# A change to a kernel

A Trainium2 kernel in raw Bass. Each change is traced through the code before it is run; then its result is given, and at the end why.

## The inputs

From the reference program:

~~~python
D_MODEL = 2048
BATCH = 1
SEQ = 256
DEPTH = 2
MIX_WIDTH = D_MODEL
HEAD_DIM = 128
ATTN_WIDTH = MIX_WIDTH // 2
N_HEADS = ATTN_WIDTH // HEAD_DIM
POOL_WIDTH = MIX_WIDTH - ATTN_WIDTH
POOL_WINDOWS = (2, 4, 8, 16)
N_POOL_GROUPS = len(POOL_WINDOWS)
POOL_GROUP = POOL_WIDTH // N_POOL_GROUPS
IN_WIDTH = 3 * ATTN_WIDTH + POOL_WIDTH
DILATED_CONFIGS = ((128, 1), (512, 4), (2048, 16))
Q_BLOCK = 64
ROPE_DIM = HEAD_DIM // 4
ROPE_THETA = 500000.0
D_FF = 4 * D_MODEL
EPS = 1e-6
NEG_BIG = -1e30
kernel_name = "hybrid_dilated_attn_multiscale_pool_encoder"
_drawn_inputs = setup_inputs
def setup_inputs(seed: int = 0) -> dict:
    key = jax.random.key(seed)
    ks = jax.random.split(key, 16)
    f32 = jnp.float32
    def gain(k, n):
        return 1.0 + 0.05 * jax.random.normal(k, (DEPTH, n), f32)
    x = jax.random.normal(ks[0], (BATCH, SEQ, D_MODEL), f32)
    positions = jnp.broadcast_to(jnp.arange(SEQ, dtype=jnp.int32), (BATCH, SEQ))
    return {
        "x": x,
        "positions": positions,
        "g_mix_pre": gain(ks[1], D_MODEL),
        "w_in": jax.random.normal(ks[2], (DEPTH, D_MODEL, IN_WIDTH), f32) * D_MODEL ** -0.5,
        "g_attn_out": gain(ks[3], ATTN_WIDTH),
        "w_pool": jax.random.normal(ks[4], (DEPTH, N_POOL_GROUPS, POOL_GROUP, POOL_GROUP), f32) * POOL_GROUP ** -0.5,
        "pool_scale": 1.0 + 0.1 * jax.random.normal(ks[5], (DEPTH, POOL_WIDTH), f32),
        "g_pool_out": gain(ks[6], POOL_WIDTH),
        "w_out": jax.random.normal(ks[7], (DEPTH, MIX_WIDTH, D_MODEL), f32) * MIX_WIDTH ** -0.5,
        "g_mix_post": gain(ks[8], D_MODEL),
        "g_ffn_pre": gain(ks[9], D_MODEL),
        "w_up": jax.random.normal(ks[10], (DEPTH, D_MODEL, D_FF), f32) * D_MODEL ** -0.5,
        "w_down": jax.random.normal(ks[11], (DEPTH, D_FF, D_MODEL), f32) * D_FF ** -0.5,
        "g_ffn_post": gain(ks[12], D_MODEL),
    }
def setup_inputs(seed=0):
    import zlib
    import numpy as np
    out = dict(_drawn_inputs(seed))
    spreads = {}
    factors = {}
    for name, (base, spread) in spreads.items():
        noise = np.random.default_rng([zlib.crc32(name.encode()), seed]).standard_normal(out[name].shape)
        drawn = base * np.exp(spread * noise) if base else spread * noise
        out[name] = __import__('jax').numpy.asarray(drawn.astype(out[name].dtype))
    for name, factor in factors.items():
        out[name] = (out[name] * factor).astype(out[name].dtype)
    return out
~~~

## The kernel

This version passes the check below. Parts that the changes do not touch are left out, as marked.

~~~python
import numpy as np
import concourse.bass as bass
from concourse import mybir
F32 = mybir.dt.float32
F32R = mybir.dt.float32r
I32 = mybir.dt.int32
ALU = mybir.AluOpType
ACT = mybir.ActivationFunctionType
AX = mybir.AxisListType
P = 128
D = 2048
SEQ = 256
DEPTH = 2
T = SEQ // P
# ... lines 15 to 17 left out
GROUP = HALF_W // len(WINDOWS)
D_FF = 4 * D
ROPE = 32
# ... lines 21 to 23 left out
CH = 512
KT = D // P
PAIRS = 4
FF_GROUPS = D_FF // D
UNITS_A = 8
CHUNKS = D // CH
HU_B1 = 2 * UNITS_A
HU_B2 = HU_B1 + CHUNKS
HU_F = HU_B2 + CHUNKS
HU_GROUP = 4 * CHUNKS
HU_LAYER = HU_F + FF_GROUPS * HU_GROUP
ACC_B1 = UNITS_A
ACC_B2 = ACC_B1 + CHUNKS
ACC_F = ACC_B2 + CHUNKS
ACC_LAYER = ACC_F + FF_GROUPS * 2 * CHUNKS
TB_Y = 4
# ... lines 40 to 46 stand in the diff
XG_LAYER = 24
SQ_Y = 8
SQ_B2 = 10
SQ_H2 = 18
SQ_F = 26
SQ_LAYER = 34
RS_X1, RS_P, RS_A, RS_POST1, RS_X2, RS_POST2 = 0, 2, 3, 4, 6, 8
RS_LAYER = 10
COL_X1, COL_P, COL_A, COL_POST1, COL_X2, COL_POST2 = 0, 2, 4, 6, 8, 10
# ... lines 56 to 61 left out
BAND = P + max(WINDOWS) // 2
BAND_AT = SEQ - BAND
RING = 2 * PAIRS
RAW = PAIRS
# ... lines 66 to 70 left out
def build(nc, x_in, positions, g_mix_pre, w_in, g_attn_out, w_pool, pool_scale, g_pool_out,
          w_out, g_mix_post, g_ffn_pre, w_up, w_down, g_ffn_post, out):
    top = [((nc.sbuf_base + 31) // 32) * 32]
    def region(nbytes):
        at = top[0]
# ... lines 76 to 78 left out
    def at(name, shape, dtype, offset):
        return nc.alloc_sbuf_tensor_at(name, shape, dtype, offset=offset)
    def own(name, shape, dtype=F32):
        return at(name, shape, dtype, region(4 * int(np.prod(shape[1:]))))
    x = own("x", [P, T, D])
    raw = own("raw", [P, RAW, 2 * CH])
    w_hi = own("w_hi", [P, RING, 2 * CH], F32R)
    w_lo = own("w_lo", [P, RING, 2 * CH], F32R)
    r_h = region(2 * 4 * KT * SEQ)
    h_hi = at("h_hi", [P, KT, SEQ], F32R, r_h)
    h_lo = at("h_lo", [P, KT, SEQ], F32R, r_h + 4 * KT * SEQ)
    qk_t = at("qk_t", [P, 2, 2 * SEQ], F32, r_h)
    probs = at("probs", [P, 2, T, SEQ], F32, r_h + 4096)
    probs_t = at("probs_t", [P, 2, T, SEQ], F32, r_h + 8192)
    o_sq = at("o_sq", [P, 2 * SEQ], F32, r_h + 12288)
    o_sqsum = at("o_sqsum", [P, 2 * SEQ], F32, r_h + 14336)
    r_f = region(2 * 4 * KT * SEQ)
    f_hi = at("f_hi", [P, KT, SEQ], F32R, r_f)
    f_lo = at("f_lo", [P, KT, SEQ], F32R, r_f + 4 * KT * SEQ)
    w_pool_s = at("w_pool_s", [P, len(WINDOWS) * 2, GROUP], F32, r_f)
    scale_row = at("scale_row", [P, HALF_W], F32, r_f + 4 * KT * SEQ)
    r_acc = region(4 * T * D)
    acc = at("acc", [P, T, D], F32, r_acc)
    pooled_t = at("pooled_t", [P, 2 * len(WINDOWS), SEQ], F32, r_acc)
    tmp_i = at("tmp_i", [P, T, SEQ], I32, r_acc)
    tmp = [at(f"tmp{n}", [P, T, SEQ], F32, r_acc + 2048 * (n + 1)) for n in range(3)]
    r_qkv = region(4 * 6 * T * CH)
    assert r_qkv == r_acc + 4 * T * D
    proj = at("proj", [P, UNITS_A, T, CH], F32, r_acc + 4 * D)
    y = at("y", [P, 2, T, CH], F32, r_acc + 4 * D)
# ... lines 109 to 114 stand in the diff
    rope_tmp = at("rope_tmp", [P, 4, 4, 4, ROPE // 2], F32, r_xg)
    ident = own("ident", [P, P])
    bias = own("bias", [P, T, SEQ])
    band = own("band", [P, len(WINDOWS), T, BAND])
    rows_mix = at("rows_mix", [2 * KT, P], F32, r_f)
    rows_others = at("rows_others", [4 * KT, P], F32, r_f + 4 * P)
    gains_d = own("gains_d", [P, 2, DEPTH + 1, KT])
    gains_half = own("gains_half", [P, 2, DEPTH + 1, KT // 2])
    gain = own("gain", [P, G_LAYER])
# ... lines 124 to 130 left out
    rstd = own("rstd", [P, 12])
# ... lines 132 to 141 left out
    acc_bank = [nc.alloc_psum_tensor(f"acc_bank{t}", [P, CH], F32) for t in range(T)]
    t_bank = [nc.alloc_psum_tensor(f"t_bank{n}", [P, CH], F32) for n in range(2)]
    s_bank = [nc.alloc_psum_tensor(f"s_bank{n}", [P, CH], F32) for n in range(2)]
    o_bank = nc.alloc_psum_tensor("o_bank", [P, CH], F32)
    ssa_bank = nc.alloc_psum_tensor("ssa_bank", [P, CH], F32)
    sem = nc.alloc_semaphore
    gains_loaded, others_loaded, pos_loaded = (sem("gains_loaded"), sem("others_loaded"),
                                               sem("pos_loaded"))
    ones_made, warm_done = sem("ones_made"), sem("warm_done")
    x_loaded = [sem(f"x_loaded{n}") for n in range(3)]
    raw_loaded = [sem(f"raw_loaded{p}") for p in range(RAW)]
    pool_w_loaded, scale_loaded = sem("pool_w_loaded"), sem("scale_loaded")
    post_row_loaded = sem("post_row_loaded")
    stored = sem("stored")
    hi_made, lo_made, w_used = sem("hi_made"), sem("lo_made"), sem("w_used")
    acc_done = sem("acc_done")
    acc_free = [sem(f"acc_free{t}") for t in range(T)]
    tb_done = [sem(f"tb_done{n}") for n in range(2)]
    tb_free = [sem(f"tb_free{n}") for n in range(2)]
    x_ready, xg_ready = sem("x_ready"), sem("xg_ready")
    st_hi, st_lo = sem("st_hi"), sem("st_lo")
# ... lines 163 to 168 stand in the diff
                                                      sem("band_ready"), sem("bias_ready"))
    angle_ready, rope_table_ready = sem("angle_ready"), sem("rope_table_ready")
    pooled_done, pooled_ready, y_done, y_ready = (sem("pooled_done"), sem("pooled_ready"),
                                                  sem("y_done"), sem("y_ready"))
    rope_step = sem("rope_step")
    s_done, score_ready, max_ready = sem("s_done"), sem("score_ready"), sem("max_ready")
    exp_done, rden_ready, prob_ready = sem("exp_done"), sem("rden_ready"), sem("prob_ready")
    o_done, o_squared, o_summed = sem("o_done"), sem("o_squared"), sem("o_summed")
    ssa_done = sem("ssa_done")
    def h_cols(t):
        return slice(t * P, (t + 1) * P)
# ... lines 180 to 187 stand in the diff
        else:
            eng.wait_ge(w_used, RING + PAIRS * hu + PAIRS)
    with nc.Block() as block:
        @block.sync
        def _(sp):
            sp.dma_start(rows_mix[:, :], g_mix_pre.rearrange("l (k p) -> (l k) p", p=P)
                         ).then_inc(gains_loaded, 16)
            x_rows = x_in[0].rearrange("(t p) d -> t p d", p=P)
            sp.dma_start(x[:, 0, 0:D // 2], x_rows[0][:, 0:D // 2]).then_inc(x_loaded[0], 16)
            def load_half(w, l, row, col, hu):
                for p in range(PAIRS):
                    sp.wait_ge(lo_made, hu * PAIRS + p + 1)
                    src = w[ld(l, 1), ld(row + p * 2 * P, 2 * P), ld(col, CH)]
# ... lines 201 to 203 left out
            def load_unit(w, l, row, col, hu):
                load_half(w, l, row, col, hu)
                load_half(w, l, row + HALF_W, col, hu + 1)
            def load_post_row(g, l):
                src = g[ld(l, 1), :].to_broadcast([P, D])
                sp.dma_start(post_row[:, :], src).then_inc(post_row_loaded, 16)
            def load_group(l, g):
                hu = l * HU_LAYER + HU_F + g * HU_GROUP
                with sp.Fori(0, CHUNKS) as u:
                    load_unit(w_up, l, 0, g * D + u * CH, hu + u * 2)
                with sp.Fori(0, CHUNKS) as c:
                    load_unit(w_down, l, g * D, c * CH, hu + 2 * CHUNKS + c * 2)
            with sp.Fori(0, DEPTH) as l:
                hu = l * HU_LAYER
                with sp.Fori(0, 2) as u:
                    load_unit(w_in, l, 0, 3 * HALF_W + u * CH, hu + u * 2)
                sp.wait_ge(acc_done, l * ACC_LAYER + 1)
                sp.dma_start(w_pool_s[:, :, :],
                             w_pool[ld(l, 1)].rearrange("a g (c p) d -> p (a g c) d", p=P)
                             ).then_inc(pool_w_loaded, 16)
                sp.dma_start(scale_row[:, :], pool_scale[ld(l, 1), :].to_broadcast([P, HALF_W])
                             ).then_inc(scale_loaded, 16)
                with sp.Fori(0, 6) as u:
                    load_unit(w_in, l, 0, u * CH, hu + 4 + u * 2)
                sp.wait_ge(post_ready, T_INIT + l * 4 * CHUNKS)
                load_post_row(g_mix_post, l)
                with sp.Fori(0, CHUNKS) as c:
                    load_half(w_out, l, HALF_W, c * CH, hu + HU_B1 + c)
                with sp.Fori(0, CHUNKS) as c:
                    load_half(w_out, l, 0, c * CH, hu + HU_B2 + c)
                with sp.Fori(0, FF_GROUPS - 1) as g:
                    load_group(l, g)
                sp.wait_ge(post_ready, T_INIT + l * 4 * CHUNKS + 2 * CHUNKS)
                load_post_row(g_ffn_post, l)
                load_group(l, FF_GROUPS - 1)
            out_rows = out[0].rearrange("(t p) d -> t p d", p=P)
            for t in range(T):
                for c in range(CHUNKS):
                    sp.wait_ge(x_ready, 16 * DEPTH + t * CHUNKS + c + 1)
                    sp.dma_start(out_rows[t][:, c_cols(c)], x[:, t, c_cols(c)]).then_inc(stored, 16)
# ... lines 244 to 254 stand in the diff
                    kt = k0 + 2 * p + k
                    xh, xl = hi[:, kt, h_cols(t)], lo[:, kt, h_cols(t)]
                    wh = w_hi[:, slot, c_cols(k)]
                    wl = w_lo[:, slot, c_cols(k)]
                    pe.matmul(bank[:, :], xh, wh, start=begin and k == 0, stop=False)
                    pe.matmul(bank[:, :], xh, wl, start=False, stop=False)
                    mm = pe.matmul(bank[:, :], xl, wh, start=False, stop=end and k == 1)
                if t == 1:
# ... lines 263 to 276 stand in the diff
                    pe.wait_ge(x_ready, l * 16 + 8 * h + i + 1)
                    if i >= 2:
                        pe.wait_ge(xg_ready, l * XG_LAYER + (0, XG_H2)[h] + i - 1)
                    for j in range(4):
                        tr = pe.transpose(t_bank[i % 2][:, h_cols(j)],
                                          x[:, t, c * CH + j * P:c * CH + (j + 1) * P],
                                          ident[:, :])
                    tr.then_inc(tb_done[i % 2], 1)
            def h_first_unit(l, h):
                def before(n, p):
                    if (n, p) == (1, 1):
                        h_turns(l, h, (4, 5))
                    if (n, p) == (2, 1):
                        h_turns(l, h, (6, 7))
                    if p % 2 == 0:
                        pe.wait_ge(st_lo, XG_SLOTS + l * XG_LAYER + (0, XG_H2)[h]
                                   + 2 * n + p // 2 + 1)
                return before
            pe.sem_inc(w_used, RING)
            for n in range(2):
                pe.sem_inc(acc_free[n], 1)
            pe.wait_ge(ident_made, 2)
            pe.wait_ge(gains_loaded, 16)
            pe.transpose(s_bank[0][:, 0:2 * KT], rows_mix[:, :], ident[0:2 * KT, 0:2 * KT]
# ... lines 301 to 303 left out
            pe.transpose(s_bank[1][:, 0:4 * KT], rows_others[:, :], ident[0:4 * KT, 0:4 * KT]
                         ).then_inc(gains_turned, 1)
            h_turns(0, 0, (2, 3))
            with pe.Fori(0, DEPTH) as l:
                hu0 = l * HU_LAYER
                a0 = l * ACC_LAYER
# ... lines 310 to 313 left out
                def pooled(g):
                    if g >= 2:
                        pe.wait_ge(pooled_ready, l * 4 + g - 1)
                    for ct in range(2):
                        ch = g * GROUP + ct * P
                        src = [proj[:, ch // CH, t, ch % CH:ch % CH + P] for t in range(T)]
                        dst = s_bank[g % 2]
# ... lines 321 to 325 left out
                        mm = pe.matmul(dst[:, o + BAND:o + SEQ], src[1],
                                       band[:, g, 1, BAND - BAND_AT:BAND], start=True, stop=True)
                    mm.then_inc(pooled_done, 1)
                def pool_out(g):
# ... lines 330 to 334 left out
                    for t in range(T):
                        for ct in range(2):
                            mm = pe.matmul(s_bank[g % 2][:, t * GROUP:(t + 1) * GROUP],
                                           pooled_t[:, 2 * g + ct, h_cols(t)],
                                           w_pool_s[:, 2 * g + ct, :], start=ct == 0, stop=ct == 1)
                    mm.then_inc(y_done, 1)
                def y_turn(i):
# ... lines 342 to 348 left out
                    tr.then_inc(tb_done[i % 2], 1)
                def turn_qk(c):
                    if c == 0:
                        pe.wait_ge(rope_step, l * 12 + 12)
                    for e in range(2):
# ... lines 354 to 363 left out
                        tr.then_inc(tb_done[e], 1)
                def scores(c):
                    for e in range(2):
# ... lines 367 to 371 left out
                        for t in range(T):
                            mm = pe.matmul(s_bank[e][:, t * SEQ:(t + 1) * SEQ],
                                           qk_t[:, e, h_cols(t)], qk_t[:, e, SEQ:2 * SEQ],
                                           start=True, stop=True)
                        mm.then_inc(s_done, 1)
                def turn_probs(c):
                    for e in range(2):
# ... lines 379 to 385 left out
                        tr.then_inc(tb_done[e], 1)
                def mix_values(c):
                    if c == 0:
                        for t in range(T):
                            pe.wait_ge(acc_free[t], a0 + 8 + 1)
# ... lines 391 to 393 left out
                    for e in range(2):
                        h = 2 * c + e
                        pe.wait_ge(tb_free[e], l * 8 + 2 * c + 2)
                        for kt in range(T):
                            mm = pe.matmul(o_bank[:, e * SEQ:(e + 1) * SEQ],
                                           proj[:, 6 + h // 4, kt, h_cols(h % 4)],
                                           probs_t[:, e, kt, :], start=kt == 0, stop=kt == 1)
                    mm.then_inc(o_done, 1)
                def with_v0(n, p):
                    if (n, p) == (0, 2):
                        for t in range(T):
                            pe.wait_ge(acc_free[t], a0 + 2 + 1)
# ... lines 406 to 445 left out
                for c0 in range(0, CHUNKS, 2):
                    for t in range(T):
                        for c in (c0, c0 + 1):
                            for p in range(PAIRS):
# ... lines 450 to 453 left out
                                pair(t, p, hu0 + HU_B2 + c, c % 2, f_hi, f_lo, 0,
                                     (acc_bank, s_bank)[c % 2][t], True, True,
                                     a0 + ACC_B2 + c - min(c, 1))
                                if (c, t, p) == (0, 0, 0):
                                    pe.wait_ge(o_summed, l * 4 + 4)
                                    for tt in range(T):
                                        for e in range(2):
                                            o = e * SEQ + tt * P
                                            mm = pe.matmul(ssa_bank[:, tt:tt + 1],
                                                           o_sqsum[:, o:o + P], ones[:, :],
                                                           start=e == 0, stop=e == 1)
                                    mm.then_inc(ssa_done, 1)
                                if (c, t, p) == (2, 1, 2):
# ... lines 467 to 506 stand in the diff
                        unit(hu + HU_GROUP - 2, r + 2 * CHUNKS - 1, f_hi, f_lo, down_last)
                group(0, True, False)
                with pe.Fori(1, FF_GROUPS - 1) as g:
                    group(g, False, False)
                group(FF_GROUPS - 1, False, True)
        @block.scalar
        def _(act):
            def split_hi(hu, half, which=range(PAIRS)):
                for p in which:
                    act.wait_ge(raw_loaded[p], hu * 16 + 16)
                    act.wait_ge(w_used, hu * PAIRS + p + 1)
                    act.copy(w_hi[:, half * PAIRS + p, :], raw[:, p, :]).then_inc(hi_made, 1)
            def stationary_hi(i, dst, slot, k):
                act.wait_ge(xg_ready, i + 1)
                act.copy(dst, xg[:, slot, :].rearrange("p (k n) -> p k n", k=k)).then_inc(st_hi, 1)
            def h_chunks(l, h, which):
                for i in which:
                    t, c = i // CHUNKS, i % CHUNKS
                    stationary_hi(l * XG_LAYER + (0, XG_H2)[h] + i,
                                  h_hi[:, 4 * c:4 * c + 4, h_cols(t)], i % 2, 4)
            def h_squares(l, h, t):
                for c in range(CHUNKS):
# ... lines 529 to 532 left out
                    act.activation(junk[:, :], x[:, t, c_cols(c)], ACT.Square,
                                   accum_out=ss_x[:, t, c:c + 1]).then_inc(sq_done, 1)
            def h_first_unit(l, h, hu):
                split_hi(hu + 1, 1, (1, 2, 3))
                h_squares(l, h, 0)
                h_chunks(l, h, range(4, 8))
                h_squares(l, h, 1)
            def take_proj(l, u, t):
                act.wait_ge(rstd_ready, T + l * RS_LAYER + RS_X1 + t + 1)
                result_stands(act, t, l * ACC_LAYER + u, l * HU_LAYER + u * 2 + 1)
                act.mul(proj_out(u, t), acc_bank[t][:, :], rstd[:, COL_X1 + t:COL_X1 + t + 1]
                        ).then_inc(acc_free[t], 1)
# ... lines 545 to 549 left out
            act.copy(warm[:, :], ones[:, :]).then_inc(warm_done, 1)
# ... lines 551 to 568 left out
            with act.Fori(0, DEPTH) as l:
                hu0 = l * HU_LAYER
                a0 = l * ACC_LAYER
# ... lines 572 to 608 left out
                def take_qk(c):
                    for e in range(2):
                        act.wait_ge(tb_done[e], l * TB_LAYER + TB_QK + 2 * c + 1)
                        act.copy(qk_t[:, e, :], t_bank[e][:, :]).then_inc(tb_free[e], 1)
# ... lines 613 to 627 left out
                def take_probs_t(c):
                    for e in range(2):
                        act.wait_ge(tb_done[e], l * TB_LAYER + TB_QK + 2 * c + 2)
# ... lines 631 to 633 left out
                def take_mix(t, c):
                    act.wait_ge(rstd_ready, T + l * RS_LAYER + RS_P + 1)
                    result_stands(act, t, a0 + ACC_B1 + c, hu0 + HU_B1 + c)
                    act.mul(acc[:, t, c_cols(c)], acc_bank[t][:, :],
                            rstd[:, COL_P + t:COL_P + t + 1]).then_inc(acc_free[t], 1)
                for c in range(CHUNKS):
# ... lines 640 to 644 left out
                    act.activation(o_sq[:, :], o_bank[:, :], ACT.Square).then_inc(o_squared, 1)
# ... lines 646 to 649 left out
                    stationary_hi(xg0 + XG_O + c, f_hi[:, 2 * c:2 * c + 2, :], c % 2, 2)
                    split_hi(hu + 1, 1 - c % 2, (1, 2, 3))
# ... lines 652 to 654 left out
                    split_hi(hu + 2, c % 2, (0,))
                take_mix(1, CHUNKS - 1)
                split_hi(hu0 + HU_B2 + 1, 1, (1, 2, 3))
                def post_square(base, n, result, t, c):
                    act.wait_ge(acc_free[t], 1 + result + 1)
                    act.wait_ge(sq_done, l * SQ_LAYER + base + n)
                    act.activation(junk[:, :], acc[:, t, ld(c * CH, CH)], ACT.Square,
                                   accum_out=ss_post[:, t, ld(c, 1)]).then_inc(sq_done, 1)
                def mix_square(t, c):
                    post_square(SQ_B2, mix_order(t, c), a0 + ACC_B2 + c, t, c)
                mix_square(0, 0)
                mix_square(0, 1)
                split_hi(hu0 + HU_B2 + 2, 0)
                mix_square(1, 0)
                split_hi(hu0 + HU_B2 + 3, 1)
                mix_square(1, 1)
                hu_f = hu0 + HU_F
                mix_square(0, 2)
                mix_square(0, 3)
                split_hi(hu_f, 0)
                h_chunks(l, 1, (0, 1))
                mix_square(1, 2)
# ... lines 677 to 709 stand in the diff
                            split_hi(hu + 8 + c * 2 + 2, 0)
                            split_hi(hu + 8 + c * 2 + 3, 1)
                        return
                    r = a0 + ACC_F + g * 8 + CHUNKS
                    with act.Fori(0, CHUNKS - 1) as c:
                        post_square(SQ_F, c * 2, r + c, 0, c)
                        split_hi(hu + 8 + c * 2 + 2, 0)
                        split_hi(hu + 8 + c * 2 + 3, 1)
                        post_square(SQ_F, c * 2 + 1, r + c, 1, c)
                    c = CHUNKS - 1
                    post_square(SQ_F, 2 * c, r + c, 0, c)
                    with act.If(l < DEPTH - 1):
                        split_hi(hu + HU_GROUP, 0)
                        h_chunks(l + 1, 0, (0, 1))
                        h_chunks(l + 1, 0, (2, 3))
                        split_hi(hu + HU_GROUP + 1, 1, (0,))
# ... lines 726 to 728 left out
                with act.Fori(1, FF_GROUPS - 1) as g:
                    group(g, False, False)
                group(FF_GROUPS - 1, False, True)
        @block.vector
        def _(dve):
            def split_lo(hu, half, which=range(PAIRS)):
                for p in which:
                    dve.wait_ge(hi_made, hu * PAIRS + p + 1)
                    slot = half * PAIRS + p
                    dve.tensor_tensor(w_lo[:, slot, :], raw[:, p, :],
                                      w_hi[:, slot, :].bitcast(F32), ALU.subtract
                                      ).then_inc(lo_made, 1)
            def scaled(i, slot, bank, g, k):
                dve.wait_ge(st_lo, i + 1)
                dve.tensor_tensor(
                    xg[:, slot, :].rearrange("p (k n) -> p k n", k=k),
                    bank[:, :].rearrange("p (k n) -> p k n", k=k),
                    gain[:, g:g + k, None].to_broadcast([P, k, CH // k]), ALU.mult
                    ).then_inc(xg_ready, 1)
            def mean(col, src):
                dve.tensor_scalar(src, src, 1.0 / D, EPS, ALU.mult, ALU.add,
                                  accum_out=mean_sq[:, col:col + 1]).then_inc(mean_ready, 1)
            def add_posts(l, h, which):
                for i in which:
                    t, c = i // CHUNKS, i % CHUNKS
                    col = (COL_POST2, COL_POST1)[h] + t
                    dve.wait_ge(rstd_ready, l * RS_LAYER + h * (RS_POST1 + T) + t + 1)
                    dve.wait_ge(post_ready, l * 4 * CHUNKS + h * (2 * CHUNKS)
                                + (ff_order, mix_order)[h](t, c) + 1)
                    dve.scalar_tensor_tensor(x[:, t, c_cols(c)], acc[:, t, c_cols(c)],
                                             rstd[:, col:col + 1], x[:, t, c_cols(c)],
                                             ALU.mult, ALU.add).then_inc(x_ready, 1)
            def h_chunks(l, h, which):
                for i in which:
                    dve.wait_ge(tb_done[i % 2], l * TB_LAYER + (0, TB_H2)[h] + i // 2 + 1)
                    scaled(l * XG_LAYER + (0, XG_H2)[h] + i, i % 2, t_bank[i % 2],
                           (G_MIX, G_FFN)[h] + 4 * (i % CHUNKS), 4)
            def mean_x(l, h, t):
                dve.wait_ge(sq_done, l * SQ_LAYER + (0, SQ_H2)[h] + 4 + 4 * t)
                mean((COL_X1, COL_X2)[h] + t, ss_x[:, t, :])
            def h_first_unit(l, h, hu):
                add_posts(l, h, (4, 5))
                split_lo(hu + 1, 1, (2, 3))
                mean_x(l, h, 0)
                h_chunks(l, h, (4, 5))
# ... lines 774 to 780 stand in the diff
            dve.memset(gains_d[:, :, DEPTH, :], 0.0).then_inc(setup_done, 1)
            dve.memset(gains_half[:, :, DEPTH, :], 0.0).then_inc(setup_done, 1)
            dve.wait_ge(gains_turned, 1)
            dve.tensor_copy(gain[:, G_MIX:G_MIX + KT], s_bank[0][:, 0:KT]).then_inc(gain_ready, 1)
            dve.tensor_copy(gains_d[:, 0, 0:DEPTH, :],
                            s_bank[0][:, 0:2 * KT].rearrange("p (l k) -> p l k", l=DEPTH)
                            ).then_inc(gains_ready, 1)
            dve.wait_ge(x_loaded[0], 16)
            dve.sem_inc(x_ready, 2)
            dve.wait_ge(gain_ready, 1)
            h_chunks(0, 0, (0, 1))
            split_lo(0, 0, (0, 1))
            dve.wait_ge(x_loaded[1], 16)
            dve.sem_inc(x_ready, 2)
            h_chunks(0, 0, (2, 3))
            split_lo(0, 0, (2, 3))
            dve.wait_ge(gains_turned, 2)
            half = KT // 2
            for at_col, n, src in ((G_FFN, KT, 0), (G_ATTN, half, 2 * KT), (G_POOL, half, 3 * KT)):
                dve.tensor_copy(gain[:, at_col:at_col + n], s_bank[1][:, src:src + n]
                                ).then_inc(gain_ready, 1)
            dve.tensor_copy(gains_d[:, 1, 0:DEPTH, :],
                            s_bank[1][:, 0:2 * KT].rearrange("p (l k) -> p l k", l=DEPTH)
                            ).then_inc(gains_ready, 1)
            for n in range(2):
                src = s_bank[1][:, (2 + n) * KT:(3 + n) * KT]
# ... lines 807 to 813 left out
            with dve.Fori(0, DEPTH) as l:
                hu0 = l * HU_LAYER
                a0 = l * ACC_LAYER
# ... lines 817 to 827 left out
                for t in range(T):
                    dve.wait_ge(acc_free[t], 1 + a0 + 6)
# ... lines 830 to 836 left out
                    for n, (a, b) in enumerate(((x1, cs), (x2, sn), (x2, cs), (x1, sn))):
                        dve.tensor_tensor(rope_tmp[:, n], a, b, ALU.mult).then_inc(rope_step, 1)
# ... lines 839 to 860 left out
                for i in range(4):
                    t, c = Y_ORDER[i]
                    dve.wait_ge(tb_done[i % 2], l * TB_LAYER + TB_Y + i // 2 + 1)
# ... lines 864 to 866 left out
                dve.tensor_scalar(mean_sq[:, COL_P:COL_P + 2], ss_p[:, :], 1.0 / HALF_W, EPS,
                                  ALU.mult, ALU.add).then_inc(mean_ready, 1)
                def masked_scores(c):
                    for e in range(2):
                        h = 2 * c + e
                        dve.wait_ge(s_done, l * HEADS + h + 1)
                        if c > 0:
                            dve.wait_ge(tb_done[e], l * TB_LAYER + TB_QK + 2 * c)
                        dve.scalar_tensor_tensor(
                            probs[:, e].rearrange("p t n -> p (t n)"), s_bank[e][:, :],
                            float(P) ** -0.5, bias[:, :, :].rearrange("p t n -> p (t n)"),
                            ALU.mult, ALU.add).then_inc(score_ready, 1)
# ... lines 879 to 881 left out
                def normalised(c):
                    for e in range(2):
# ... lines 884 to 889 left out
                        dve.tensor_scalar(probs[:, e, 1, :], probs[:, e, 1, :], rden[:, h, 1:2],
                                          None, ALU.mult).then_inc(prob_ready, 1)
# ... lines 892 to 913 left out
                def mixed(t, c):
                    result_stands(dve, t, a0 + ACC_B2 + c, hu0 + HU_B2 + c)
                    dve.scalar_tensor_tensor(acc[:, t, c_cols(c)],
                                             (acc_bank, s_bank)[c % 2][t][:, :],
                                             rstd[:, COL_A + t:COL_A + t + 1],
                                             acc[:, t, c_cols(c)], ALU.mult, ALU.add
                                             ).then_inc(acc_free[t], 1)
                def mean_post(base, n, col, t):
                    dve.wait_ge(sq_done, l * SQ_LAYER + base + n + 1)
                    mean(col + t, ss_post[:, t, :])
                dve.wait_ge(ssa_done, l + 1)
                dve.tensor_scalar(mean_sq[:, COL_A:COL_A + 2], ssa_bank[:, 0:2],
                                  1.0 / HALF_W, EPS, ALU.mult, ALU.add).then_inc(mean_ready, 1)
                dve.wait_ge(rstd_ready, T + l * RS_LAYER + RS_A + 1)
                mixed(0, 0)
                mixed(0, 1)
                split_lo(hu0 + HU_B2 + 2, 0)
                mixed(1, 0)
                split_lo(hu0 + HU_B2 + 3, 1)
                mixed(1, 1)
                hu_f = hu0 + HU_F
                mixed(0, 2)
                mixed(0, 3)
                mean_post(SQ_B2, mix_order(0, 3), COL_POST1, 0)
                add_posts(l, 1, range(4))
                h_chunks(l, 1, (0, 1))
                split_lo(hu_f, 0, (0, 1, 2))
                mixed(1, 2)
                h_chunks(l, 1, (2, 3))
                split_lo(hu_f, 0, (3,))
                mixed(1, 3)
# ... lines 945 to 956 stand in the diff
                    dst = acc[:, t, ld(c * CH, CH)]
                    if first:
                        dve.tensor_copy(dst, acc_bank[t][:, :]).then_inc(acc_free[t], 1)
                    else:
                        dve.tensor_tensor(dst, acc_bank[t][:, :], dst, ALU.add
# ... lines 962 to 979 stand in the diff
                        split_lo(hu + 8 + c * 2 + 3, 1)
                        down_sum(g, c, 1, first)
                    if not last:
                        return
                    c = CHUNKS - 1
                    for src, at_col in ((gains_d, G_MIX), (gains_half, G_ATTN)):
                        n = 2 * src.shape[3]
                        dve.tensor_copy(gain[:, at_col:at_col + n],
                                        src[:, :, ld(l + 1, 1), :].rearrange("p y a k -> p (y a) k")
                                        ).then_inc(gain_ready, 1)
                    down_sum(g, c, 0, first)
                    mean_post(SQ_F, ff_order(0, c), COL_POST2, 0)
                    add_posts(l + 1, 0, range(4))
                    with dve.If(l < DEPTH - 1):
                        dve.wait_ge(gain_ready, 4 + 2 * l + 2)
                        h_chunks(l + 1, 0, (0, 1))
                        split_lo(hu + HU_GROUP, 0, (0, 1, 2))
                        h_chunks(l + 1, 0, (2, 3))
                        split_lo(hu + HU_GROUP, 0, (3,))
                    down_sum(g, c, 1, first)
                    with dve.If(l < DEPTH - 1):
                        split_lo(hu + HU_GROUP + 1, 1, (0,))
                    mean_post(SQ_F, ff_order(1, c), COL_POST2, 1)
                    with dve.If(l < DEPTH - 1):
                        split_lo(hu + HU_GROUP + 1, 1, (1,))
                group(0, True, False)
                with dve.Fori(1, FF_GROUPS - 1) as g:
# ... lines 1007 to 1010 left out
        def _(pool):
            def stationary_lo(i, hi, lo, slot, k):
                pool.wait_ge(st_hi, i + 1)
                pool.tensor_tensor(lo, xg[:, slot, :].rearrange("p (k n) -> p k n", k=k),
                                   hi.bitcast(F32), ALU.subtract).then_inc(st_lo, 1)
# ... lines 1016 to 1021 left out
            def h_first_unit(l, h):
                root(l, (RS_X1, RS_X2)[h], (COL_X1, COL_X2)[h])
                h_chunks(l, h, range(4, 8))
                root(l, (RS_X1, RS_X2)[h] + 1, (COL_X1, COL_X2)[h] + 1)
            def root(l, rs, col, n=1):
                pool.wait_ge(mean_ready, l * RS_LAYER + rs + 1)
                pool.tensor_tensor(rstd[:, col:col + n], mean_sq[:, col:col + n],
                                   minus_half[:, 0:n], ALU.pow).then_inc(rstd_ready, 1)
# ... lines 1030 to 1035 left out
            pool.sem_inc(st_lo, XG_SLOTS)
            pool.sem_inc(rstd_ready, T)
            pool.sem_inc(post_ready, T_INIT)
            pool.memset(ident[:, :], 0.0).then_inc(ident_made, 1)
# ... lines 1040 to 1049 left out
            def rope_tables():
                ang, theta_c, r, turns, p1, p2 = (a[:, :, :] for a in rt)
                q = rt_i[:, :, :]
                half = ROPE // 2
# ... lines 1054 to 1098 left out
            def bias_table():
# ... lines 1100 to 1120 left out
                pool.sem_inc(bias_ready, 1)
            def band_table():
# ... lines 1123 to 1143 left out
                pool.sem_inc(band_ready, 1)
# ... lines 1145 to 1197 left out
~~~

## The check

Each version is built for the chip and then run in the instruction-level simulator with its race detector on. The run must end, and the outputs must be finite and agree with the reference within bounds. A version can fail by a data race, a semaphore race, a deadlock, NaN or inf, wrong values, a read of memory that it has not written, or a refusal by the build. The simulator fills memory that was never written with NaN and refuses most reads of bytes that still belong to an earlier tile.

## Change 1, to the kernel above

~~~diff
--- before.py
+++ after.py
@@ -40,7 +40,7 @@
 TB_QK = 6
 TB_H2 = 14
 TB_F = 18
-TB_LAYER = TB_F + FF_GROUPS * CHUNKS
+TB_LAYER = TB_F + 1
 XG_Y = 8
 XG_O = 12
 XG_H2 = 16
@@ -109,6 +109,7 @@
     junk = at("junk", [P, CH], F32, r_qkv + 4 * T * CH)
     junk_y = at("junk_y", [P, 2, CH], F32, r_acc)
     act_f = at("act_f", [P, T, CH], F32, r_qkv)
+    rstd_row = at("rstd_row", [P, SEQ], F32, r_qkv + 4 * (T + 1) * CH + 4 * T * CH)
     post_row = own("post_row", [P, D])
     r_xg = region(4 * XG_SLOTS * CH)
     xg = at("xg", [P, XG_SLOTS, CH], F32, r_xg)
@@ -163,6 +164,8 @@
     sq_done, mean_ready, rstd_ready = sem("sq_done"), sem("mean_ready"), sem("rstd_ready")
     post_ready = sem("post_ready")
     f_ready, fhi_made, flo_made = sem("f_ready"), sem("fhi_made"), sem("flo_made")
+    row_done, row_ready = sem("row_done"), sem("row_ready")
+    squared = sem("squared")
     setup_done, gains_turned, gains_ready, gain_ready = (sem("setup_done"), sem("gains_turned"),
                                                          sem("gains_ready"), sem("gain_ready"))
     ident_made, table_step, band_ready, bias_ready = (sem("ident_made"), sem("table_step"),
@@ -180,8 +183,12 @@
     def c_cols(c):
         return slice(c * CH, (c + 1) * CH)
     ld = bass.ds
-    def f_out(dst, u, t):
-        return dst[:, ld(u * 4, 4), h_cols(t)]
+    def f_turned(dst, t):
+        return dst[:, 0:4, h_cols(t)]
+    def f_part(dst, u, b):
+        return dst[:, 4 * u + 2 * b:4 * u + 2 * b + 2, :]
+    def up_bank(u, b):
+        return (acc_bank, s_bank)[u % 2][b]
     def result_stands(eng, t, result, hu):
         if t == 0:
             eng.wait_ge(acc_done, result + 1)
@@ -244,11 +251,11 @@
             sp.wait_ge(stored, 16 * T * CHUNKS)
         @block.tensor
         def _(pe):
-            def pair(t, p, hu, half, hi, lo, k0, bank, first, last, result):
+            def pair(t, p, hu, half, hi, lo, k0, bank, first, last, result, spare=0):
                 slot = half * PAIRS + p
                 begin, end = first and p == 0, last and p == PAIRS - 1
                 if begin:
-                    pe.wait_ge(acc_free[t], result + 1)
+                    pe.wait_ge(acc_free[t], result + 1 - spare)
                 if t == 0:
                     pe.wait_ge(lo_made, hu * PAIRS + p + 1 + RAW)
                 for k in range(2):
@@ -263,14 +270,14 @@
                     mm.then_inc(w_used, 1)
                 elif end:
                     mm.then_inc(acc_done, 1)
-            def unit(hu, result, hi, lo, before=None):
+            def unit(hu, result, hi, lo, before=None, spare=0):
                 for n in range(4):
                     t, half = n // 2, n % 2
                     for p in range(PAIRS):
                         if before is not None:
                             before(n, p)
                         pair(t, p, hu + half, half, hi, lo, 8 * half, acc_bank[t],
-                             half == 0, half == 1, result)
+                             half == 0, half == 1, result, spare)
             def h_turns(l, h, which):
                 for i in which:
                     t, c = i // CHUNKS, i % CHUNKS
@@ -467,40 +474,69 @@
                                     h_turns(l, 1, (0, 1))
                                 if (c, t, p) == (3, 1, 0):
                                     h_turns(l, 1, (2, 3))
-                def turn_f(g, u, t):
-                    pe.wait_ge(f_ready, l * 32 + g * 8 + u * 2 + t + 1)
-                    pe.wait_ge(flo_made, l * 32 + g * 8 + u * 2 + t + 1)
+                def turn_first(t):
+                    pe.wait_ge(f_ready, l * T + t + 1)
                     for j in range(4):
                         tr = pe.transpose(t_bank[t][:, h_cols(j)], act_f[:, t, h_cols(j)],
                                           ident[:, :])
                     tr.then_inc(tb_done[t], 1)
+                def spread_rstd():
+                    pe.wait_ge(rstd_ready, T + l * RS_LAYER + RS_X2 + T)
+                    for t in range(T):
+                        mm = pe.matmul(o_bank[:, h_cols(t)],
+                                       rstd[:, COL_X2 + t:COL_X2 + t + 1].to_broadcast([P, P]),
+                                       ident[:, :], start=True, stop=True)
+                    mm.then_inc(row_done, 1)
+                def up_unit(hu, u, result, before=None):
+                    for s in range(2 * PAIRS):
+                        half, p = s // PAIRS, s % PAIRS
+                        if before is not None:
+                            before(s)
+                        if s == 0:
+                            for b in range(2):
+                                pe.wait_ge(acc_free[b], result)
+                        pe.wait_ge(lo_made, (hu + half) * PAIRS + p + 1 + RAW)
+                        for n in range(4):
+                            b = n // 2
+                            dst = up_bank(u, b)[:, (n % 2) * SEQ:(n % 2 + 1) * SEQ]
+                            for k in range(2):
+                                kt = 2 * s + k
+                                col = k * CH + n * P
+                                wh = w_hi[:, s, col:col + P]
+                                wl = w_lo[:, s, col:col + P]
+                                begin = s == 0 and k == 0 and n % 2 == 0
+                                end = s == 2 * PAIRS - 1 and k == 1 and n % 2 == 1
+                                pe.matmul(dst, wh, h_hi[:, kt, :], start=begin, stop=False)
+                                pe.matmul(dst, wh, h_lo[:, kt, :], start=False, stop=False)
+                                mm = pe.matmul(dst, wl, h_hi[:, kt, :], start=False, stop=end)
+                            if s == 2 * PAIRS - 1 and n == 1:
+                                mm.then_inc(acc_done, 1)
+                        mm.then_inc(w_used, 1)
                 def group(g, first, last):
                     hu = hu0 + HU_F + g * HU_GROUP
                     r = a0 + ACC_F + g * (2 * CHUNKS)
-                    h_before = h_first_unit(l, 1) if first else None
-                    def up_first(n, p):
-                        if h_before is not None:
+                    if first:
+                        h_before = h_first_unit(l, 1)
+                        def up_first(n, p):
                             h_before(n, p)
-                        if (n, p) == (3, 2):
-                            turn_f(g, 0, 0)
-                    unit(hu, r, h_hi, h_lo, up_first)
-                    with pe.Fori(1, CHUNKS) as u:
-                        def up_next(n, p):
-                            if (n, p) == (1, 2):
-                                turn_f(g, u - 1, 1)
+                            if (n, p) == (3, 1):
+                                spread_rstd()
                             if (n, p) == (3, 2):
-                                turn_f(g, u, 0)
-                        unit(hu + u * 2, r + u, h_hi, h_lo, up_next)
+                                turn_first(0)
+                        unit(hu, r, h_hi, h_lo, up_first)
+                    for u in range(1 if first else 0, CHUNKS):
+                        def up_next(s):
+                            if first and u == 1 and s == 1:
+                                turn_first(1)
+                        up_unit(hu + u * 2, u, r + u, up_next)
                     def down_first(n, p):
-                        if (n, p) == (1, 2):
-                            turn_f(g, CHUNKS - 1, 1)
-                        if p == 0:
-                            pe.wait_ge(flo_made, T + l * 32 + g * 8 + (3, 7, 4, 8)[n])
+                        if n < 2:
+                            pe.wait_ge(flo_made, l * 32 + g * 8 + max(2, 4 * n + p + 1))
                     def down_last(n, p):
                         if (n, p) in ((2, 3), (3, 1)):
                             with pe.If(l < DEPTH - 1):
                                 h_turns(l + 1, 0, (0, 1) if n == 2 else (2, 3))
-                    unit(hu + 2 * CHUNKS, r + CHUNKS, f_hi, f_lo, down_first)
+                    unit(hu + 2 * CHUNKS, r + CHUNKS, f_hi, f_lo, down_first, 1)
                     with pe.Fori(1, CHUNKS - 1 if last else CHUNKS) as c:
                         unit(hu + 2 * CHUNKS + c * 2, r + CHUNKS + c, f_hi, f_lo)
                     if last:
@@ -677,33 +713,45 @@
                 h_chunks(l, 1, (2, 3))
                 split_hi(hu_f + 1, 1, (0,))
                 mix_square(1, 3)
-                def activate(g, u, t):
+                def activate_first(t):
                     act.wait_ge(rstd_ready, T + l * RS_LAYER + RS_X2 + t + 1)
-                    result_stands(act, t, a0 + ACC_F + g * 8 + u,
-                                  hu0 + HU_F + g * HU_GROUP + u * 2 + 1)
+                    result_stands(act, t, a0 + ACC_F, hu0 + HU_F + 1)
                     act.activation(act_f[:, t, :], acc_bank[t][:, :], ACT.Relu,
                                    scale=rstd[:, COL_X2 + t:COL_X2 + t + 1]
                                    ).then_inc(acc_free[t], 1)
-                    act.wait_ge(acc_free[t], 1 + a0 + ACC_F + g * 8 + u + 1)
+                    act.wait_ge(acc_free[t], 1 + a0 + ACC_F + 1)
                     act.activation(act_f[:, t, :], act_f[:, t, :], ACT.Square
                                    ).then_inc(f_ready, 1)
-                def f_chunk_hi(g, u, t):
-                    act.wait_ge(tb_done[t], l * TB_LAYER + TB_F + g * 4 + u + 1)
-                    act.copy(f_out(f_hi, u, t), t_bank[t][:, :].rearrange("p (k n) -> p k n", k=4)
+                def turned_hi(t):
+                    act.wait_ge(tb_done[t], l * TB_LAYER + TB_F + 1)
+                    act.copy(f_turned(f_hi, t), t_bank[t][:, :].rearrange("p (k n) -> p k n", k=4)
                              ).then_inc(fhi_made, 1)
+                def up_first(hu):
+                    activate_first(0)
+                    split_hi(hu + 2, 0)
+                    turned_hi(0)
+                    split_hi(hu + 3, 1, (0, 1, 2))
+                    activate_first(1)
+                    split_hi(hu + 3, 1, (3,))
+                    turned_hi(1)
                 def up_unit(g, u, hu):
-                    activate(g, u, 0)
                     split_hi(hu + 2, 0)
-                    f_chunk_hi(g, u, 0)
-                    split_hi(hu + 3, 1, (0, 1, 2))
-                    activate(g, u, 1)
-                    split_hi(hu + 3, 1, (3,))
-                    f_chunk_hi(g, u, 1)
+                    split_hi(hu + 3, 1)
+                    i = l * 2 * (FF_GROUPS * CHUNKS - 1) + 2 * (g * CHUNKS + u - 1)
+                    for b in range(2):
+                        act.wait_ge(acc_free[b], 1 + a0 + ACC_F + g * 8 + u + 1)
+                        act.activation(act_f[:, b, :], act_f[:, b, :], ACT.Square
+                                       ).then_inc(squared, 1)
+                        act.wait_ge(squared, i + b + 1)
+                        act.copy(f_part(f_hi, u, b),
+                                 act_f[:, b, :].rearrange("p (k n) -> p k n", k=2)
+                                 ).then_inc(fhi_made, 1)
                 def group(g, first, last):
                     hu = hu0 + HU_F + g * HU_GROUP
                     if first:
                         h_first_unit(l, 1, hu)
-                    with act.Fori(0, CHUNKS) as u:
+                        up_first(hu)
+                    for u in range(1 if first else 0, CHUNKS):
                         up_unit(g, u, hu + u * 2)
                     if not last:
                         with act.Fori(0, CHUNKS) as c:
@@ -774,7 +822,6 @@
                 add_posts(l, h, (6, 7))
                 h_chunks(l, h, (6, 7))
             dve.sem_inc(lo_made, RAW)
-            dve.sem_inc(flo_made, T)
             dve.memset(ones[:, :], 1.0).then_inc(ones_made, 1)
             dve.memset(rstd[:, :], 1.0).then_inc(setup_done, 1)
             dve.memset(acc[:, 1, :], 0.0).then_inc(setup_done, 1)
@@ -945,12 +992,31 @@
                 split_lo(hu_f + 1, 1, (0,))
                 mean_post(SQ_B2, mix_order(1, 3), COL_POST1, 1)
                 split_lo(hu_f + 1, 1, (1,))
-                def f_chunk_lo(g, u, t):
-                    dve.wait_ge(fhi_made, l * 32 + g * 8 + u * 2 + t + 1)
-                    dve.tensor_tensor(f_out(f_lo, u, t),
+                def turned_lo(t):
+                    dve.wait_ge(fhi_made, l * 32 + t + 1)
+                    dve.tensor_tensor(f_turned(f_lo, t),
                                       t_bank[t][:, :].rearrange("p (k n) -> p k n", k=4),
-                                      f_out(f_hi, u, t).bitcast(F32), ALU.subtract
+                                      f_turned(f_hi, t).bitcast(F32), ALU.subtract
                                       ).then_inc(flo_made, 1)
+                def take_row():
+                    dve.wait_ge(row_done, l + 1)
+                    dve.tensor_copy(rstd_row[:, :], o_bank[:, 0:SEQ]).then_inc(row_ready, 1)
+                def take_up(g, u):
+                    for b in range(2):
+                        result_stands(dve, b, a0 + ACC_F + g * 8 + u,
+                                      hu0 + HU_F + g * HU_GROUP + u * 2 + 1)
+                        dve.scalar_tensor_tensor(
+                            act_f[:, b, :].rearrange("p (k n) -> p k n", k=2),
+                            up_bank(u, b)[:, :].rearrange("p (k n) -> p k n", k=2), 0.0,
+                            rstd_row[:, None, :].to_broadcast([P, 2, SEQ]), ALU.max, ALU.mult
+                            ).then_inc(acc_free[b], 1)
+                def up_lo(g, u):
+                    for b in range(2):
+                        dve.wait_ge(fhi_made, l * 32 + g * 8 + u * 2 + b + 1)
+                        dve.tensor_tensor(f_part(f_lo, u, b),
+                                          act_f[:, b, :].rearrange("p (k n) -> p k n", k=2),
+                                          f_part(f_hi, u, b).bitcast(F32), ALU.subtract
+                                          ).then_inc(flo_made, 1)
                 def down_sum(g, c, t, first):
                     result_stands(dve, t, a0 + ACC_F + g * 8 + CHUNKS + c,
                                   hu0 + HU_F + g * HU_GROUP + 2 * CHUNKS + c * 2 + 1)
@@ -962,18 +1028,21 @@
                                           ).then_inc(acc_free[t], 1)
                 def group(g, first, last):
                     hu = hu0 + HU_F + g * HU_GROUP
-                    def up_unit(u, at_start):
-                        split_lo(hu + u * 2 + 2, 0)
-                        if at_start:
-                            mean_x(l, 1, 1)
-                        f_chunk_lo(g, u, 0)
-                        split_lo(hu + u * 2 + 3, 1)
-                        f_chunk_lo(g, u, 1)
                     if first:
                         h_first_unit(l, 1, hu)
-                        up_unit(0, True)
-                    with dve.Fori(1 if first else 0, CHUNKS) as u:
-                        up_unit(u, False)
+                        split_lo(hu + 2, 0)
+                        mean_x(l, 1, 1)
+                        turned_lo(0)
+                        take_row()
+                        split_lo(hu + 3, 1)
+                        turned_lo(1)
+                        dve.wait_ge(row_ready, l + 1)
+                    for u in range(1 if first else 0, CHUNKS):
+                        split_lo(hu + u * 2 + 2, 0)
+                        split_lo(hu + u * 2 + 3, 1, (0, 1, 2))
+                        take_up(g, u)
+                        split_lo(hu + u * 2 + 3, 1, (3,))
+                        up_lo(g, u)
                     with dve.Fori(0, CHUNKS - 1 if last else CHUNKS) as c:
                         down_sum(g, c, 0, first)
                         split_lo(hu + 8 + c * 2 + 2, 0)
~~~

### Trace

1. Hunks in order.
   - `TB_LAYER` becomes 18 + 1 = 19.
   - `rstd_row` is added at r_qkv + 10240, 1024 bytes.
   - Semaphores `row_done`, `row_ready` and `squared` are added.
   - `f_turned`, `f_part` and `up_bank` replace `f_out`. Up results alternate `acc_bank` and `s_bank` by `u % 2`.
   - `pair` and `unit` gain `spare`, which lowers the `acc_free` threshold.
   - PE: `turn_first`, `spread_rstd` (into `o_bank`), `up_unit` with weights stationary, and new `flo_made` waits in `down_first`.
   - ACT: `activate_first`, `turned_hi`, `up_first`, and an `up_unit` that squares `act_f` and copies it to `f_hi`.
   - DVE: the `flo_made` seed is removed; `turned_lo`, `take_row`, `take_up` and `up_lo` are added; the group body is reordered.

2. `TB_LAYER`. Each layer does 14 turns per bank up to `TB_H2`, 4 for h2, then one `turn_first` per bank. That is 19, and `turned_hi` waits `l * TB_LAYER + TB_F + 1`, the last of them. Closed.

3. `rstd_row` placement. `act_f` covers r_qkv + 0..4095 and `junk` covers 4096..6143, so 10240..11263 touches neither. It lies inside `proj` at offset 18432, in unit 4. The next layer's `proj` writes on ACT wait for a `rstd_ready` of layer l+1. That follows DVE `mean_post`, issued after every `take_up`. Closed.

4. `spread_rstd`. out[i,j] = sum over k of rstd[k] * ident[k,j] = rstd[j], so each row holds the per-token scale. The wait is T + 10l + 6 + 2, which covers both `RS_X2` roots. Could this deadlock at (3,1)?
   - The second root needs `mean_x(l, 1, 1)`, which follows `split_lo(hu + 2, 0)`.
   - That split needs `w_used` for the first half, which PE gave at n=2.
   - ACT reaches `split_hi(hu + 2, 0)` after `activate_first(0)`. That needs only the first root and the n=1 end.
   - No cycle. The stationary operand has a step of 0 in the free dimension; dim 0 still steps one row, as the Trainium skill's SBUF page asks.

5. `up_unit` arithmetic. `kt = 2 * s + k` equals the old 8*half + 2p + k. Output chunk n holds features u*512 + n*128 + partition, and `f_part` puts n = 2b + k at kt 4u + n. In each bank `start` is true only for the even n at s = 0, k = 0. The odd half then meets cleared bits and overwrites, as the Trainium skill's PSUM page gives for disjoint columns in one bank. The last matmul of n=3 carries `w_used`, and that of n=1 at s=7 carries `acc_done`. One `acc_done` and eight `w_used` per unit match `result_stands`. Closed.

6. First group around u = 1. PE s=1 calls `turn_first(1)`, which waits `f_ready` 2l + 2. ACT gives it after `split_hi(hu + 3, 1, (0, 1, 2))`, whose slots PE freed in unit 0. DVE `turned_lo(1)` waits `fhi_made` 2, so PE has read `act_f` before `take_up` writes it. `row_ready` is waited before `take_up`. Closed.

7. `flo_made` and `squared`. Per layer `flo_made` gets 2 turned plus 30 from the 15 other units, 32 in all. `down_first` waits 4n + p + 1, at least 2: slot (n=1, p=0) uses kt 8, 9, which is index 4 and count 5. `squared` gets 30 per layer, and its base at g=0, u=1 is 0. Both match.

8. `acc_free` thresholds. Each bank's count starts at 1, so after results 0..N-1 are taken it is 1 + N. A writer of result R that must see R-1 taken needs R + 1. `up_unit` waits only `pe.wait_ge(acc_free[b], result)`, which proves results up to R-2 taken.
   - Group 0, u=1, R = r+1, `s_bank`: results up to r-1 taken. The last mix in `s_bank` is r-1. Good.
   - u=2, R = r+2, `acc_bank`: result r taken. Good.
   - u=3, `s_bank`: r+1 taken. Good.
   - Down c=0, R = r+4, spare 1: r+2 taken, the last in `acc_bank`. Good.
   - Down c=1..3: full wait R + 1. Good.

9. The seam between groups. For g=1 the loop starts at u=0, R = r' = r+8, and `up_bank(0, b)` is `acc_bank[b]`. Result r'-1 = r+7 is down c=3 of group 0, also in `acc_bank[b]`. The wait is `acc_free[b]` >= r+8, which is met once r+6 (down c=2) is taken. Nothing in that wait covers r+7.

10. Does another wait cover it? PE at s=0 also waits `lo_made` for hu+16, p=0. DVE's trip c=3 in a group that is not last issues:
    - `down_sum(g, c, 0, first)`
    - `split_lo(hu + 8 + c * 2 + 2, 0)`, which is half unit hu+16
    - `split_lo(hu + 8 + c * 2 + 3, 1)`, which is half unit hu+17
    - `down_sum(g, c, 1, first)`

    The `lo_made` value for hu+16, p=0 comes after `down_sum` of t=0, so `acc_bank[0]` is protected. `down_sum` of t=1 comes later, after hu+17. The wait proves nothing about `acc_bank[1]`.

11. Timing on that bank. `split_lo` of hu+17, p=3 needs `hi_made`, so ACT needs `w_used` for hu+15, p=3, which is the last pair of down c=3 on PE. Only then can DVE split that slot and start reading `acc_bank[1]`. PE meanwhile goes on to s=0. Its `lo_made` for hu+16, p=0 needed only the n=2 use of the last unit. At n=2 it issues `start=begin` true into `acc_bank[1][:, 0:SEQ]`. The waits of s=0 require neither hu+17 nor `down_sum(g, 3, 1)`. The tensor write and the vector read of one bank are unordered. The Trainium skill's PSUM page says two engines on one bank and quadrant are not arbitrated, and `start` then overwrites the result.

12. Remaining places. `f_hi` in group 1 is written by ACT only after `acc_free` of the new result, hence after PE's down reads. `t_bank` reuse in `down_last` follows `x_ready`, issued by DVE after `turned_lo`. `act_f` reuse by `take_up(u+1)` follows `up_lo(u)`, which waited for ACT's copy. `o_bank` is reused next layer after many later `lo_made` values. No fault in these.

13. Weighing. The one fault is the missing order between `down_sum(0, 3, 1, ...)` reading `acc_bank[1]` and the first `up_unit` of group 1 writing it, already in layer 0. It is missing on every schedule, and no earlier deadlock or bad count appears. Wrong sums could follow, but the unordered access to a PSUM bank is met first. The forecast is a data race.

Verdict before the run: it fails with a data race (chance of passing: 4 in 100).

### Result

The version failed with a data race.

~~~text
PsumBankConflict: PSUM bank conflict (core 0): DVE READ(acc_bank1) and the earlier PE WRITE(acc_bank1) both use PSUM bank 1, partitions 0-31, and nothing orders them: the earlier instruction is PE instruction #2477 and engine DVE is only synchronized with PE instructions through #2440.
Prior Instruction I-3720 :  PE Matmult out=[dt.float32@acc_bank1_set:[[512, 128], [1, 256]]] in=[dt.float32r@h_hi_53_set+512:[[4096, 128], [1, 256]], dt.float32r@w_hi_51_set+1280:[[8192, 128], [1, 128]]] start_tensor_calc=False stop_tensor_calc=False tile_size=(128, 128) tile_position=(0, 0) 
Current Instruction I-9646 : DVE TensorCopy out=[dt.float32@acc_64_set:R[DVE_tmp_9651][[4096, 128], [1, 512]]] in=[dt.float32@acc_bank1_set:[[512, 128], [1, 512]]]  update:S[acc_free1]++1
~~~

## Trying a fix

Steps 9 to 11 found this: the earlier PE Matmult into `acc_bank1` is `up_unit` at u=0 of group 1, and the DVE TensorCopy (`acc_free1`) is `down_sum(0, 3, 1, True)`. DVE knows PE only through #2440, before #2477. Only u=0 follows a down result in its own bank.

~~~diff
--- before.py
+++ after.py
@@ -495,5 +495,5 @@
                         if s == 0:
                             for b in range(2):
-                                pe.wait_ge(acc_free[b], result)
+                                pe.wait_ge(acc_free[b], result + (1 if u == 0 else 0))
                         pe.wait_ge(lo_made, (hu + half) * PAIRS + p + 1 + RAW)
                         for n in range(4):
~~~

At u=0 the wait becomes r + 1, the count once result r - 1, down c=3, is taken from both banks. That sum needs weight splits of hu+16 and hu+17, whose slots PE freed in the down unit, so no cycle forms. Units 1 to 3 keep the lower count, sound because banks alternate. The remaining risk is a second fault in a later group or layer that the early stop hid; recounted totals show none. Chance of passing: 85 in 100.

The patched version passed the check.

The run confirms that the count of r + 1 at u=0 supplies the missing order in the simulator; the patched version was not run on a chip. The patch cures the fault and keeps the whole change. It gives up one overlap: both waits stand before n=0, so the s=0 matmuls into `acc_bank[0]` now also wait for `down_sum` of t=1.

## Why change 1 failed

The rule comes from the code: the `acc_free` count starts at 1, so a writer of result R needs R + 1 when R - 1 used the same bank, unless another wait covers that read, as `lo_made` does here for `acc_bank[0]` but not for `acc_bank[1]`. Alternating banks excuse one count inside a group, not at the seam between groups. Before the change, `pair` waited `result + 1` for every unit, each bank on its own semaphore.

A chip could be harmed: by the PSUM page cited in step 11, colliding accesses to one bank and quadrant are not arbitrated, and colliding reads mostly get wrong data.

The trace in hindsight. Steps 9 to 11 decided it, and they hold. The message shows a matmul of s=1, where step 11 spoke of s=0; the same missing wait covers both. The patched version changes none of the lines cleared in steps 2 to 7 and 12, so its pass supports them in the simulator. Step 3 rests partly on left-out lines, since `proj_out` is not printed.

To carry over. When a change alternates PSUM banks by a loop index and lowers a free-count wait to match, check the seams where one phase's last result and the next phase's first share a bank. There each bank needs the full count or another wait that follows the last read of that bank.
